# A change to a kernel

A Trainium2 kernel in raw Bass. Each change is traced through the code before it is run; then its result is given, and at the end why.

## The inputs

From the reference program:

~~~python
D_MODEL = 1024
BATCH = 1
SEQ = 1024
DEPTH = 1
DEC_BATCH = 8
DEC_SEQ = 1
PAST_LEN = 1024
PAGE_SIZE = 128
N_HEADS = 8
HEAD_DIM = 64
D_ATTN = N_HEADS * HEAD_DIM
IDX_HEADS = 4
IDX_DIM = 64
TOPK_MAX = 256
Q_BLOCK = 128
SSM_WIDTH = 512
GROUP_CH = 16
N_GROUPS = SSM_WIDTH // GROUP_CH
STATE_DIM = 64
D_FF = 2816
NORM_EPS = 1e-6
NEG_BIG = -1e30
PROJ_SIZES = (D_ATTN, D_ATTN, D_ATTN, IDX_HEADS * IDX_DIM, IDX_DIM, IDX_HEADS, SSM_WIDTH, 2 * D_MODEL)
PROJ_DIM = sum(PROJ_SIZES)
PROJ_SPLITS = [int(s) for s in np.cumsum(PROJ_SIZES)[:-1]]
kernel_name = "dsa_s5_gated_macaron_step"
~~~

The reference program's inputs, by name, type and shape:

~~~text
x_prompt: float32 [1, 1024, 1024]
x_sample: float32 [8, 1, 1024]
cache_k: float32 [1, 80, 128, 8, 64]
cache_v: float32 [1, 80, 128, 8, 64]
cache_kidx: float32 [1, 80, 128, 64]
state_ssm_re: float32 [1, 8, 32, 64]
state_ssm_im: float32 [1, 8, 32, 64]
page_table: int32 [8, 8]
g_ffn1: float32 [1, 1024]
w1_gate: float32 [1, 1024, 2816]
w1_up: float32 [1, 1024, 2816]
w1_down: float32 [1, 2816, 1024]
g_mix: float32 [1, 1024]
w_in: float32 [1, 1024, 4420]
a_re: float32 [1, 32, 64]
a_im: float32 [1, 32, 64]
log_dt: float32 [1, 32]
b_re: float32 [1, 32, 64, 16]
b_im: float32 [1, 32, 64, 16]
c_re: float32 [1, 32, 16, 64]
c_im: float32 [1, 32, 16, 64]
d_skip: float32 [1, 512]
w_glu: float32 [1, 512, 512]
b_glu: float32 [1, 512]
w_pa: float32 [1, 512, 1024]
w_pb: float32 [1, 512, 1024]
w_out: float32 [1, 1024, 1024]
g_ffn2: float32 [1, 1024]
w2_gate: float32 [1, 1024, 2816]
w2_up: float32 [1, 1024, 2816]
w2_down: float32 [1, 2816, 1024]
g_final: float32 [1024]
~~~

## The kernel

This version passes the check below. Parts that the changes do not touch are left out, as marked.

~~~python
from collections import namedtuple
from contextlib import ExitStack
import numpy as np
import concourse.bass as bass
from concourse import mybir
F32 = mybir.dt.float32
F32R = mybir.dt.float32r
I32 = mybir.dt.int32
U32 = mybir.dt.uint32
ALU = mybir.AluOpType
ACT = mybir.ActivationFunctionType
AX = mybir.AxisListType
P = 128
D = 1024
KD = D // P
TP, TS = 1024, 8
T = TP + TS
NCH = 3
CH = T // NCH
# ... lines 20 to 24 left out
class Space:
    pass
def record(name, fields):
# ... lines 28 to 34 stand in the diff
            if n >= 3:
                act.wait_ge(s.sum, s.was.sum + n - 2)
            nc.scalar.activation(m.sg[:, n % 3, :], m.x[:, k, cols(c)], ACT.Square).then_inc(s.sq, 1)
    squares(0)
# ... lines 39 to 44 stand in the diff
            n = c * KD + k
            act.wait_ge(s.xn, s.was.xn + n + 1)
            nc.scalar.activation(m.xn[:, k, 0, cols(c)], m.hf[:, n % 3, :], ACT.Copy).then_inc(s.hi, 1)
def norm_pe(nc, pe, m, s):
    for n in range(NCH * KD):
        c, k = divmod(n, KD)
        if c == 2 and k == 0:
            pe.wait_ge(s.var, s.was.var + 1)
# ... lines 53 to 55 left out
def norm_dve(nc, dve, m, s, gain):
    for c in range(NCH):
        dve.wait_ge(s.sum, s.was.sum + KD * (c + 1))
        nc.vector.tensor_scalar(m.rstd[:, 0, :], m.ps[:, 6 + c % 2, :CH], 1.0 / D, EPS, ALU.mult,
                                ALU.add).then_inc(s.var, 1)
        dve.wait_ge(s.std, s.was.std + c + 1)
        nc.vector.reciprocal(m.rstd[:, 2, :], m.rstd[:, 1, :]).then_inc(s.rs, 1)
        dve.wait_ge(s.rs, s.was.rs + c + 1)
        for k in range(KD):
            n = c * KD + k
            if n >= 3:
                dve.wait_ge(s.lo, s.was.lo + n - 2)
# ... lines 68 to 84 stand in the diff
                sp.wait_ge(s.wlo, s.was.wlo + 2 * f + half - 1)
            w = (w_gate, w_up)[half].rearrange("(k p) n -> p k n", p=P)
            sp.dma_start(m.wr[:, half, :].rearrange("p (k n) -> p k n", k=KD),
                         w[:, :, bass.ds(f * P, P)]).then_inc(s.wraw[half], 16)
    def down(p, skip_wait=False):
        for e in range(2):
# ... lines 91 to 97 stand in the diff
    with sp.Fori(0, (NPAIR - 1) // 2) as i:
        for q in range(2):
            p = 2 * i + 1 + q
# ... lines 101 to 112 stand in the diff
            if used:
                act.wait_ge(s.mul, s.was.mul + NCH * (f - 1) + c + 1)
            nc.scalar.activation(m.sg[:, c, :], m.ps[:, c, :CH], ACT.Silu).then_inc(s.silu, 1)
    def split_down(p, used=True):
        for e in range(2):
            act.wait_ge(s.draw[e], s.was.draw + 16 * (p + 1))
            if used:
                act.wait_ge(s.down, s.was.down + NCH * KD * p)
            nc.scalar.activation(m.dh[:, e, 0, :], m.dr[:, e, :], ACT.Copy).then_inc(s.dhi, 1)
    def pair(p, e0_used=True, last=False):
        f = 2 * p
# ... lines 124 to 145 stand in the diff
            nc.gpsimd.tensor_tensor(m.hh[:, slot, 1, cols(c)], m.hf[:, c, :],
                                    m.hh[:, slot, 0, cols(c)].bitcast(F32), ALU.subtract).then_inc(s.hlo, 1)
    def split_down(p):
        for e in range(2):
            pool.wait_ge(s.dhi, s.was.dhi + 2 * p + e + 1)
            nc.gpsimd.tensor_tensor(m.dh[:, e, 1, :], m.dr[:, e, :],
                                    m.dh[:, e, 0, :].bitcast(F32), ALU.subtract).then_inc(s.dlo, 1)
    def pair(p, par, last=False):
# ... lines 154 to 164 stand in the diff
        pair(2 * i + 2, 0)
    pair(NPAIR - 2, 1)
    pair(NPAIR - 1, 0, last=True)
def ffn_pe(nc, pe, m, s):
    def gate_up(f, e, used=True):
        pe.wait_ge(s.wlo, s.was.wlo + 2 * f + 2)
        for c in range(NCH):
            if not used:
# ... lines 173 to 183 left out
    def down(p, par, used=True):
# ... lines 185 to 211 left out
    down(NPAIR - 1, 0)
def ffn_dve(nc, dve, m, s):
    def hidden(f, slot, used=True, reuse=True):
# ... lines 215 to 220 stand in the diff
                                    ALU.mult).then_inc(s.mul, 1)
            dve.wait_ge(s.mul, s.was.mul + NCH * f + c + 1)
            nc.vector.tensor_copy(m.hh[:, slot, 0, cols(c)], m.hf[:, c, :]).then_inc(s.hhi, 1)
    def accumulate(p):
        for n in range(NCH * KD):
            o, c = divmod(n, NCH)
            dve.wait_ge(s.down, s.was.down + NCH * KD * p + n + 1)
# ... lines 228 to 247 left out
NORM_ADDS = dict(sq=NCH * KD, sum=NCH * KD, var=NCH, std=NCH, rs=NCH, xn=NCH * KD, hi=NCH * KD, lo=NCH * KD)
FFN_ADDS = dict(whi=2 * NF, wlo=2 * NF, gate=NCH * NF, up=NCH * NF, silu=NCH * NF, mul=NCH * NF, hhi=NCH * NF,
# ... lines 250 to 253 left out
    s["wraw"] = [sem(f"{name}_gate_landed"), sem(f"{name}_up_landed")]
    s["draw"] = [sem(f"{name}_down_even_landed"), sem(f"{name}_down_odd_landed")]
    return s
def after_uses(s, norms, ffns):
    was = {n: norms * c for n, c in NORM_ADDS.items()} | {n: ffns * c for n, c in FFN_ADDS.items()}
    return record("FfnSems", s | {"was": record("Counts", was)})
def ffn_memory(sb, m, name):
    m.wh = sb(f"{name}_weights_split", [P, 4, 2, KD * P], F32R)
    m.wr = sb(f"{name}_weights_raw", [P, 2, KD * P])
# ... lines 263 to 268 left out
N_HEADS, HD = 8, 64
D_ATTN = N_HEADS * HD
IDX_HEADS, IDX = 4, 64
TOPK = 256
SSM_W = 512
C_Q, C_K, C_V = 0, D_ATTN, 2 * D_ATTN
C_QI = 3 * D_ATTN
C_KI = C_QI + IDX_HEADS * IDX
C_U = C_KI + IDX + IDX_HEADS
C_G = C_U + SSM_W
NB = TP // P
NEG = -1e30
TAKEN = -3e38
GROUPS = (("ki", C_KI, IDX + IDX_HEADS, 1), ("qi", C_QI, P, 2), ("q", C_Q, P, 4), ("k", C_K, P, 4),
# ... lines 283 to 292 left out
def mix_memory(sb, m):
    m.qT = sb("q_T", [P, 4, T])
    m.kT = sb("k_T", [P, 4, T])
    m.qiT = sb("q_index_T", [P, 2, T])
    m.kiw = sb("k_index_and_weights_T", [P, T])
    m.ki2 = sb("k_index_T_high", [P, T])
    m.score = sb("scores", [P, SCORE_COLS])
    m.wi = sb("index_weights", [P, NB, IDX_HEADS])
    m.top8 = sb("top8", [P, 8])
    m.smp_i = sb("sample_index_rows", [TS, IDX_HEADS * IDX + IDX_HEADS])
    m.bias01 = sb("bias_of_first_blocks", [P, 2 * P])
def proj_memory(sb, m):
    m.ph = sb("in_weights_split", [P, 2, 2, KD * P], F32R)
    m.pr = sb("in_weights_raw", [P, 2, KD * P])
    m.tmp = sb("projected", [P, 2, T])
# ... lines 308 to 314 stand in the diff
        if units <= 2:
            for j in range(units):
                body(name, j, (f + j) % 2, f + j)
# ... lines 318 to 322 left out
def run_units(engine, body, after=lambda name: None):
    for name in each_unit(engine, body):
        after(name)
TOKEN_MAJOR = ("ki", "q", "k", "v", "u")
TMAJ_BEFORE = {}
_n = 0
for _name, _, _, _units in GROUPS:
    TMAJ_BEFORE[_name] = _n
# ... lines 331 to 360 stand in the diff
            act.wait_ge(s.score, IDX_HEADS * (NB - 2))
        for c in range(NCH):
            act.wait_ge(s.mm, NCH * u + c + 1)
            src = m.ps[:width, 3 * par + c, :CH]
            if name in ("q", "k"):
                to = m.qT if name == "q" else m.kT
                nc.scalar.activation(to[:, bass.ds(j, 1), cols(c)].rearrange("p a t -> p (a t)"), src, ACT.Copy)
# ... lines 368 to 376 left out
    def turn_out(name, j, par, u):
        width = IDX if name == "ki" else P
# ... lines 379 to 381 left out
        for half in range(2):
            act.wait_ge(s.tr, 3 * n + half + 1)
            if name == "u":
                dst = m.stage[:].rearrange("p b n -> p (b n)").rearrange("p (g r c) -> p g r c", g=8, r=8)
                dst = dst[:, :, 4 * half:4 * half + 4, :]
                src = m.ps[:, 6 + half, :].rearrange("p (r g c) -> p g r c", r=4, g=8)
            else:
                dst = m.stage[:, 4 * half:4 * half + 4, :width]
                src = m.ps[:, 6 + half, :].rearrange("p (b n) -> p b n", b=4)[:, :, :width]
# ... lines 391 to 401 left out
        act.dma_start(smp[:, c0], m.stage_s[:, :width]).then_inc(s.dram, 16)
    def after(name):
        if name == "ki":
            act.wait_ge(s.ev, NCH)
            act.dma_start(m.ki2[IDX:2 * IDX, :], m.kiw[0:IDX, :]).then_inc(s.ki_copied, 16)
            act.wait_ge(s.wi_T, 1)
            nc.scalar.activation(m.wi[:].rearrange("p b h -> p (b h)"), m.ps[:, 6, :NB * IDX_HEADS],
# ... lines 409 to 414 stand in the diff
            act.wait_ge(s.wi, 3)
            act.dma_start(o.qi_s, m.smp_i[:, :2 * P]).then_inc(s.smp_out, 16)
            act.dma_start(o.wi_s, m.smp_i[:, 2 * P:]).then_inc(s.smp_out, 16)
            for n, (b, h) in enumerate((b, h) for b in range(2, NB) for h in range(IDX_HEADS)):
                w = (b + 1) * P
                act.wait_ge(s.dots, n + 1)
                if n >= 2:
                    act.wait_ge(s.score, n - 1)
# ... lines 423 to 440 stand in the diff
        width = dict((g[0], g[2]) for g in GROUPS)[name]
        static = isinstance(u, int)
        pe.wait_ge(s.lo, u + 1)
        if not (static and u < 2):
            pe.wait_ge(s.ev, NCH * (u - 1))
        if name == "q":
            pe.wait_ge(s.relu, IDX_HEADS * (NB - 2))
# ... lines 448 to 458 left out
    def turn(name, j, par, u):
        width = IDX if name == "ki" else P
        n = u - FIRST[name] + TMAJ_BEFORE[name]
        src = m.kiw[:, :] if name == "ki" else m.tmp[:, par, :]
# ... lines 463 to 483 left out
    def after(name):
# ... lines 485 to 492 left out
        for n, (b, h) in enumerate((b, h) for b in range(2, NB) for h in range(IDX_HEADS)):
            lo = (h % 2) * IDX
# ... lines 495 to 497 left out
            for k0 in range(0, (b + 1) * P, 512):
                k1 = min(k0 + 512, (b + 1) * P)
                mm = nc.tensor.matmul(m.ps[:, 4 + 2 * (n % 2) + k0 // 512, :k1 - k0],
                                      m.qiT[lo:lo + IDX, h // 2, b * P:(b + 1) * P],
# ... lines 502 to 507 stand in the diff
        w = (b + 1) * P
        sc = m.score[:, SCORE_AT[b]:SCORE_AT[b] + w]
        dve.wait_ge(s.relu, n + 1)
        if h == 0:
            nc.vector.tensor_scalar(sc, m.tmp[:, n % 2, :w], m.wi[:, b, 0:1], None,
                                    ALU.mult).then_inc(s.score, 1)
        else:
            dve.wait_ge(s.score, n)
            nc.vector.scalar_tensor_tensor(out=sc, in0=m.tmp[:, n % 2, :w], scalar=m.wi[:, b, h:h + 1],
                                           in1=sc, op0=ALU.mult, op1=ALU.add).then_inc(s.score, 1)
    dve.wait_ge(s.score, IDX_HEADS * (NB - 2))
    for b in range(2, NB):
        diag = m.score[:, SCORE_AT[b] + b * P:SCORE_AT[b] + (b + 1) * P]
        nc.vector.tensor_tensor(diag, diag, m.bias01[:, P:], ALU.add).then_inc(s.chain, 1)
    dve.wait_ge(s.chain, NB - 2)
# ... lines 523 to 529 stand in the diff
    def issued(self, instruction):
        instruction.then_inc(self.sem, 1)
        self.n += 1
        return self.n
    def done(self, *instructions):
        for x in instructions:
            self.issued(x)
        self.engine.wait_ge(self.sem, self.n)
# ... lines 538 to 540 left out
def best_keys(nc, dve, steps, m, groups, k, work):
    V = nc.vector
# ... lines 543 to 546 left out
    found, cand, flip, bit, top, reach = (m.sel_i[:, q, :] for q in range(6))
# ... lines 548 to 616 left out
        steps.done(V.tensor_tensor_scan(out=place, data0=equal, data1=equal, initial=0.0, op0=ALU.add,
                                        op1=ALU.bypass))
        steps.done(V.scalar_tensor_tensor(out=equal, in0=place, scalar=need[:, q:q + 1], in1=equal,
                                          op0=ALU.is_le, op1=ALU.mult))
        steps.done(V.scalar_tensor_tensor(out=t, in0=t, scalar=lim, in1=equal, op0=ALU.is_gt, op1=ALU.add))
# ... lines 622 to 629 left out
def att_pe(nc, pe, m, s, samples):
    def qk(n):
        b, h = STEPS[n]
        lo = (h % 2) * HD
        if n >= 2:
            pe.wait_ge(s.biased, n - 1)
        for k0 in range(0, (b + 1) * P, 512):
            k1 = min(k0 + 512, (b + 1) * P)
# ... lines 638 to 650 left out
    def pv(n):
        b, h = STEPS[n]
        lo = (h % 2) * HD
# ... lines 654 to 670 left out
def att_dve(nc, dve, m, s, samples):
# ... lines 672 to 693 left out
    def low(n):
        b, h = STEPS[n]
        lo = (h % 2) * HD
# ... lines 697 to 709 left out
def att_act(nc, act, m, s, samples):
# ... lines 711 to 724 left out
    def high(n):
        b, h = STEPS[n]
        lo = (h % 2) * HD
# ... lines 728 to 739 left out
PAGE = 128
PAST = TP
# ... lines 742 to 756 stand in the diff
AT_OUT = AT_PV + PV_EVERY * TS
def smp_memory(sb, m):
    m.kidx = sb("past_k_index", [P, TS, PER_ROW, IDX])
    m.newi = sb("new_index_rows", [TS, IDX_HEADS + 1, IDX])
    m.sm8 = sb("new_small", [TS, 32 + IDX_HEADS * IDX])
def smp_views(m):
# ... lines 763 to 777 stand in the diff
    m.of = take(4 * TS).rearrange("p (j b) -> p j b", j=4)
# ... lines 779 to 785 stand in the diff
    rows = cache.rearrange("n (r q) c -> (n r) (q c)", q=PER_ROW)
# ... lines 787 to 794 stand in the diff
    sp.dma_start(m.newi[:, IDX_HEADS, :], o.ki_s).then_inc(s.small_out, 16)
    sp.dma_start(m.newi[:, :IDX_HEADS, :].rearrange("p h d -> p (h d)"), o.qi_s).then_inc(s.small_out, 16)
    sp.dma_start(m.sm8[:, 0:IDX_HEADS], o.wi_s).then_inc(s.small_out, 16)
    sp.wait_ge(s.ln_out, 1)
    sp.dma_start(o.ln_s, m.sm8[:, 16:24]).then_inc(s.small, 16)
    sp.wait_ge(s.small, 16)
    sp.dma_start(m.s64[:, 4, :], o.ln_s.rearrange("(a b) c -> a (b c)", a=1)
                 .to_broadcast([P, TS * N_HEADS])).then_inc(s.ln_in, 16)
def smp_pool(nc, pool, m, s, i):
    G = nc.gpsimd
    steps = Steps(pool, s.tree)
# ... lines 806 to 814 stand in the diff
        while n > 1:
# ... lines 816 to 823 stand in the diff
    pool.wait_ge(s.total, 1)
    G.partition_all_reduce(m.s64[:, 3, :], m.s64[:, 2, :], P, bass.bass_isa.ReduceOp.add).then_inc(s.pc, 1)
# ... lines 826 to 831 stand in the diff
        c[0] += 1
        ins.then_inc(s.c, 1)
        dve.wait_ge(s.c, c[0])
    V = nc.vector
    S = lambda n: m.s64[:, n, :]
    S2 = lambda n: m.s64[:, n, :].rearrange("p (b h) -> p b h", b=TS)
    by_page = [P, TS, PER_ROW, N_HEADS]
    per_head = lambda n: m.s64[:, n, :].rearrange("p (b a h) -> p b a h", b=TS, a=1).to_broadcast(by_page)
    def new_keys():
        dve.wait_ge(s.small_out, 96)
        ip = m.sm8[:, 32:].rearrange("p (h d) -> p h d", h=IDX_HEADS)
        link(V.tensor_tensor(ip, m.newi[:, :IDX_HEADS, :],
                             m.newi[:, IDX_HEADS:, :].to_broadcast([TS, IDX_HEADS, IDX]), ALU.mult))
        link(V.tensor_reduce(m.sm8[:, 4:8], ip, AX.X, ALU.add))
        link(V.tensor_scalar(m.sm8[:, 4:8], m.sm8[:, 4:8], 0.0, None, ALU.max))
        link(V.tensor_tensor(m.sm8[:, 4:8], m.sm8[:, 4:8], m.sm8[:, 0:4], ALU.mult))
# ... lines 848 to 872 stand in the diff
            dve.wait_ge(s.top, 2 * r + 1)
            V.match_replace(out=m.row, in_to_replace=m.sm8[:, 24:32], in_values=m.row,
                            imm_value=TAKEN).then_inc(s.top, 1)
            dve.wait_ge(s.top, 2 * r + 2)
    def mask():
        link(V.tensor_scalar(m.row, m.row, TAKEN / 2, NEG, ALU.is_gt, ALU.mult))
        dve.sem_inc(s.rows, 1)
        V.tensor_scalar(m.sm8[:, 16:24], m.sm8[:, 8:16], HD ** -0.5, m.row[:, NK - 1:NK], ALU.mult,
                        ALU.add).then_inc(s.ln_out, 1)
    def maxima():
# ... lines 883 to 890 left out
    def subtract():
# ... lines 892 to 897 left out
    def probabilities():
# ... lines 899 to 903 left out
        V.tensor_tensor(m.pn, m.s64[:TS, 5, :].rearrange("p (b h) -> p b h", b=TS),
                        m.ident[:TS, :TS, None].to_broadcast([TS, TS, N_HEADS]), ALU.mult).then_inc(s.ready, 1)
    def outputs():
        dve.wait_ge(s.vmm, TS)
        pv = m.ps[:, 7, P:P + 4 * TS * 2].rearrange("p (b j e) -> p j b e", j=4, e=2)
        for e in range(2):
            r = slice(64 * e, 64 * e + 64)
# ... lines 911 to 935 stand in the diff
            mm = nc.tensor.transpose(m.ps[:, 7, j * TS:(j + 1) * TS], m.row[:, j:NK - 1:PER_ROW],
                                     m.ident[:TS, :TS])
# ... lines 938 to 944 stand in the diff
            out = m.ps[:, 7, P + 8 * b + 2 * j:P + 8 * b + 2 * j + 2]
            for g in range(PER_ROW):
                nc.tensor.matmul(out, m.page[:, b % 2, g, j * P:(j + 1) * P], m.lg[:, b, g, 2 * j:2 * j + 2],
                                 start=(g == 0), stop=False)
            mm = nc.tensor.matmul(out, m.vnew[:, j * P:(j + 1) * P], m.pn[:, b, 2 * j:2 * j + 2],
# ... lines 950 to 958 stand in the diff
    return before
def smp_act(nc, act, m, s):
    def before(n):
        if n == AT_SOFT + 1:
            act.wait_ge(s.ready, 1)
            lg = m.lg.rearrange("p b j h -> p (b j h)")
            nc.scalar.activation(lg, lg, ACT.Exp).then_inc(s.exp, 1)
            nc.scalar.activation(m.s64[:, 5, :], m.s64[:, 5, :], ACT.Exp).then_inc(s.exp, 1)
    return before
NG, GC, NS = 32, 16, 64
L = 8
NCK = TP // L
NI = NG // 2
HI = NI // 2
# ... lines 973 to 1001 left out
    m.rows = sb("parameter_rows", [NI, 3, P])
# ... lines 1003 to 1056 left out
def ssm_act(nc, act, m, s):
# ... lines 1058 to 1095 left out
    for h in range(8):
        j, half = h // 2, h % 2
# ... lines 1098 to 1119 left out
    mm = nc.tensor.matmul
# ... lines 1121 to 1196 left out
        j, half = h // 2, h % 2
# ... lines 1198 to 1226 left out
def ssm_dve(nc, dve, m, s):
    V = nc.vector
    cnt = [0]
    def done(*ins):
        for x in ins:
            x.then_inc(s.c, 1)
        cnt[0] += len(ins)
        dve.wait_ge(s.c, cnt[0])
# ... lines 1235 to 1252 left out
    pr = lambda n: m.ps[:, 0, n * NI:(n + 1) * NI]
# ... lines 1254 to 1264 left out
    src = k("dti")
    for part in TWO_PI:
        done(V.scalar_tensor_tensor(out=k("r"), in0=k("n"), scalar=-part, in1=src, op0=ALU.mult, op1=ALU.add))
        src = k("r")
# ... lines 1269 to 1282 left out
        top = [x.to_broadcast([P, NI, n]) for x in pw(n, n + 1)]
# ... lines 1284 to 1295 left out
    sh = [P, NI, L, GC]
# ... lines 1297 to 1300 left out
    sh = [P, NI, L + 1, GC]
# ... lines 1302 to 1311 left out
    for h in range(2):
        il = slice(h * HI, (h + 1) * HI)
        E = lambda a, b: [m.E[:, q, :, a:b] for q in range(2)]
# ... lines 1315 to 1362 left out
    m.wh = sb("branch_weights_split", [P, 2, 2, KD * P], F32R)
    m.wr = sb("branch_weights_raw", [P, 2, KD * P])
# ... lines 1365 to 1391 left out
    def split(t):
        e = t % 2
        act.wait_ge((s.raw0, s.raw1)[e], 32 * (t // 2 + 1))
        if t >= 2:
            act.wait_ge(s.b, NCH * (t - 1))
        nc.scalar.activation(m.wh[:, e, 0, :], m.wr[:, e, :], ACT.Copy).then_inc(s.hi, 1)
# ... lines 1398 to 1414 left out
    def split(t):
        pool.wait_ge(s.hi, t + 1)
        nc.gpsimd.tensor_tensor(m.wh[:, t % 2, 1, :], m.wr[:, t % 2, :], m.wh[:, t % 2, 0, :].bitcast(F32),
                                ALU.subtract).then_inc(s.lo, 1)
# ... lines 1419 to 1484 left out
IO_SEMS = ("x_in0", "x_in1", "turned", "kept", "gain_in", "gain_T", "gains", "const", "sq", "sum", "var", "std",
# ... lines 1486 to 1491 left out
        rows = P if b < NB else TS
        if b >= 2:
            sp.wait_ge(s.turned, 2 * (b - 1))
        src = i.x_prompt[b * P:(b + 1) * P, :] if b < NB else i.x_sample
        sp.dma_start(m.xin[:rows, b % 2, :], src).then_inc((s.x_in0, s.x_in1)[b % 2], 16)
def in_pe(nc, pe, m, s):
# ... lines 1498 to 1500 left out
    for b in range(NB + 1):
        rows = P if b < NB else TS
# ... lines 1503 to 1512 left out
def in_act(nc, act, m, s):
    act.wait_ge(s.gain_T, 1)
    nc.scalar.activation(m.gains[:], m.ps[:, 7, :4 * KD], ACT.Copy).then_inc(s.gains, 1)
    for b in range(NB + 1):
        rows = P if b < NB else TS
# ... lines 1518 to 1529 left out
def fin_act(nc, act, m, s, o):
# ... lines 1531 to 1538 left out
    for b in range(NB + 1):
        rows = P if b < NB else TS
# ... lines 1541 to 1546 left out
def fin_pe(nc, pe, m, s):
# ... lines 1548 to 1556 left out
    for b in range(NB + 1):
        rows = P if b < NB else TS
# ... lines 1559 to 1577 left out
def fin_sp(nc, sp, m, s, i, o):
    for b in range(NB + 1):
        rows = P if b < NB else TS
        sp.wait_ge(s.staged, 2 * b + 2)
        dst = o.y_prompt[b * P:(b + 1) * P, :] if b < NB else o.y_sample
# ... lines 1583 to 1594 left out
def build_layer(nc, i, o):
    with ExitStack() as stack:
        def sem(name):
            return stack.enter_context(nc.semaphore(name))
# ... lines 1599 to 1610 left out
        base = Space()
# ... lines 1612 to 1623 left out
        base.ps = stack.enter_context(nc.psum_tensor("ps", [P, 8, 512], F32))
# ... lines 1625 to 1630 left out
        m_f1, m_f2, m_mix, m_out, m_fin = (space() for _ in range(5))
# ... lines 1632 to 1648 left out
        s_io = sems("io", IO_SEMS)
        s_ffn = ffn_sems(sem, "ffn")
        s_mix = sems("mix", MIX_SEMS)
# ... lines 1652 to 1655 left out
        s_f1, s_nm, s_f2 = after_uses(s_ffn, 0, 0), after_uses(s_ffn, 1, 1), after_uses(s_ffn, 2, 1)
# ... lines 1657 to 1662 left out
        def _(sp):
            in_sp(nc, sp, m_in, s_io, i)
            rows = PAGE // PER_ROW
            for j in range(N_PAGES):
                sp.dma_start(base.pages[rows * j:rows * (j + 1), :],
# ... lines 1668 to 1678 stand in the diff
            barrier(sp, 5)
            ssm_sp(nc, sp, m_ssm, s_ssm, i, o)
            barrier(sp, 6)
# ... lines 1682 to 1700 stand in the diff
            ssm_act(nc, act, m_ssm, s_ssm)
# ... lines 1702 to 1708 stand in the diff
        @block.vector
        def _(dve):
            nc.vector.memset(base.ones[:], 1.0).then_inc(s_io.const, 1)
            rows = PAGE // PER_ROW
            dve.wait_ge(s_io.table, 16 * N_PAGES)
            dve.wait_ge(s_io.iota, 1)
            steps = Steps(dve, s_io.steps)
# ... lines 1716 to 1738 left out
            fin_dve(nc, dve, m_fin, s_io)
        @block.gpsimd
        def _(pool):
            nc.gpsimd.memset(base.ident[:], 0.0).then_inc(s_io.const, 1)
            pool.wait_ge(s_io.const, 2)
            nc.gpsimd.affine_select(out=base.ident[:], in_=base.ident[:], compare_op=ALU.not_equal, fill=1.0,
# ... lines 1745 to 1751 stand in the diff
            pool.wait_ge(s_io.leave, 1)
            nc.gpsimd.affine_select(out=m_mix.bias01[:, P:], in_=m_mix.bias01[:, P:], compare_op=ALU.is_ge, fill=NEG,
                                    base=0, pattern=[[-1, P]], channel_multiplier=1)
# ... lines 1755 to 1761 stand in the diff
            smp_pool(nc, pool, m_mix, s_smp, i)
            barrier(pool, 5)
            ssm_pool(nc, pool, m_ssm, s_ssm)
# ... lines 1765 to 1771 stand in the diff
        def _(pe):
            in_pe(nc, pe, m_in, s_io)
            barrier(pe, 1)
            norm_pe(nc, pe, m_f1, s_f1)
            ffn_pe(nc, pe, m_f1, s_f1)
# ... lines 1777 to 1843 left out
    for name, shape in OUTS:
# ... lines 1845 to 1848 left out
~~~

## The check

Each version is built for the chip and then run in the instruction-level simulator with its race detector on. The run must end, and the outputs must be finite and agree with the reference within bounds. A version can fail by a data race, a semaphore race, a deadlock, NaN or inf, wrong values, a read of memory that it has not written, or a refusal by the build. The simulator fills memory that was never written with NaN and refuses most reads of bytes that still belong to an earlier tile.

## Change 1, to the kernel above

~~~diff
--- before.py
+++ after.py
@@ -28,7 +28,7 @@
     return namedtuple(name, list(fields))(**fields)
 def cols(c):
     return slice(c * CH, (c + 1) * CH)
-def norm_act(nc, act, m, s):
+def norm_act(nc, act, m, s, first_weights):
     def squares(c):
         for k in range(KD):
             n = c * KD + k
@@ -39,6 +39,8 @@
     for c in range(NCH):
         if c + 1 < NCH:
             squares(c + 1)
+        if c == 0:
+            first_weights()
         act.wait_ge(s.var, s.was.var + c + 1)
         nc.scalar.activation(m.rstd[:, 1, :], m.rstd[:, 0, :], ACT.Sqrt).then_inc(s.std, 1)
         for k in range(KD):
@@ -68,17 +70,14 @@
             nc.vector.scalar_tensor_tensor(out=m.hf[:, n % 3, :], in0=m.x[:, k, cols(c)],
                                            scalar=gain[:, k:k + 1], in1=m.rstd[:, 2, :],
                                            op0=ALU.mult, op1=ALU.mult).then_inc(s.xn, 1)
-def norm_pool(nc, pool, m, s):
+def norm_pool(nc, pool, m, s, first_weights):
+    first_weights()
     for n in range(NCH * KD):
         c, k = divmod(n, KD)
         pool.wait_ge(s.hi, s.was.hi + n + 1)
         nc.gpsimd.tensor_tensor(m.xn[:, k, 1, cols(c)], m.hf[:, n % 3, :],
                                 m.xn[:, k, 0, cols(c)].bitcast(F32), ALU.subtract).then_inc(s.lo, 1)
-def ffn_sp(nc, sp, m, s, w_gate, w_up, w_down, first_wait):
-    def load_unit(f, half, static):
-        u = 2 * f + half if static is None else static
-        w = (w_gate, w_up)[half]
-        return u, w
+def ffn_sp(nc, sp, m, s, w_gate, w_up, w_down):
     def gate_up(f, skip_wait=False):
         for half in range(2):
             if not skip_wait:
@@ -91,7 +90,6 @@
             if not skip_wait:
                 sp.wait_ge(s.dlo, s.was.dlo + 2 * p + e - 1)
             sp.dma_start(m.dr[:, e, :], w_down[bass.ds((2 * p + e) * P, P), :]).then_inc(s.draw[e], 16)
-    first_wait(sp)
     gate_up(0, True)
     gate_up(1)
     down(0, True)
@@ -101,12 +99,12 @@
             gate_up(2 * p)
             gate_up(2 * p + 1)
             down(p)
+def ffn_act_split(nc, act, m, s, f, e, half, used=True):
+    act.wait_ge(s.wraw[half], s.was.wraw + 16 * (f + 1))
+    if used:
+        act.wait_ge(s.up, s.was.up + NCH * (f - 1))
+    nc.scalar.activation(m.wh[:, 2 * e + half, 0, :], m.wr[:, half, :], ACT.Copy).then_inc(s.whi, 1)
 def ffn_act(nc, act, m, s):
-    def split_unit(f, e, half, used=True):
-        act.wait_ge(s.wraw[half], s.was.wraw + 16 * (f + 1))
-        if used:
-            act.wait_ge(s.up, s.was.up + NCH * (f - 1))
-        nc.scalar.activation(m.wh[:, 2 * e + half, 0, :], m.wr[:, half, :], ACT.Copy).then_inc(s.whi, 1)
     def silu(f, used=True):
         for c in range(NCH):
             act.wait_ge(s.gate, s.was.gate + NCH * f + c + 1)
@@ -124,22 +122,20 @@
         for e in range(2):
             if not (last and e):
                 for half in range(2):
-                    split_unit(f + e + 1, (e + 1) % 2, half, e0_used or e)
+                    ffn_act_split(nc, act, m, s, f + e + 1, (e + 1) % 2, half, e0_used or e)
             silu(f + e, e0_used or e)
         split_down(p, e0_used)
-    for half in range(2):
-        split_unit(0, 0, half, False)
     pair(0, False)
     with act.Fori(0, (NPAIR - 1) // 2 - 1) as i:
         pair(2 * i + 1)
         pair(2 * i + 2)
     pair(NPAIR - 2)
     pair(NPAIR - 1, last=True)
+def ffn_pool_split(nc, pool, m, s, f, e, half):
+    pool.wait_ge(s.whi, s.was.whi + 2 * f + half + 1)
+    nc.gpsimd.tensor_tensor(m.wh[:, 2 * e + half, 1, :], m.wr[:, half, :],
+                            m.wh[:, 2 * e + half, 0, :].bitcast(F32), ALU.subtract).then_inc(s.wlo, 1)
 def ffn_pool(nc, pool, m, s):
-    def split_unit(f, e, half):
-        pool.wait_ge(s.whi, s.was.whi + 2 * f + half + 1)
-        nc.gpsimd.tensor_tensor(m.wh[:, 2 * e + half, 1, :], m.wr[:, half, :],
-                                m.wh[:, 2 * e + half, 0, :].bitcast(F32), ALU.subtract).then_inc(s.wlo, 1)
     def hidden(f, slot):
         for c in range(NCH):
             pool.wait_ge(s.hhi, s.was.hhi + NCH * f + c + 1)
@@ -154,11 +150,9 @@
         for e in range(2):
             if not (last and e):
                 for half in range(2):
-                    split_unit(2 * p + e + 1, (e + 1) % 2, half)
+                    ffn_pool_split(nc, pool, m, s, 2 * p + e + 1, (e + 1) % 2, half)
             hidden(2 * p + e, 2 * par + e)
         split_down(p)
-    for half in range(2):
-        split_unit(0, 0, half)
     pair(0, 0)
     with pool.Fori(0, (NPAIR - 1) // 2 - 1) as i:
         pair(2 * i + 1, 1)
@@ -215,6 +209,8 @@
         for c in range(NCH):
             dve.wait_ge(s.silu, s.was.silu + NCH * f + c + 1)
             dve.wait_ge(s.up, s.was.up + NCH * f + c + 1)
+            if not used:
+                dve.wait_ge(s.lo, s.was.lo + NCH * KD)
             if used:
                 dve.wait_ge(s.hlo, s.was.hlo + NCH * (f - 1) + c + 1)
             nc.vector.tensor_tensor(m.hf[:, c, :], m.sg[:, c, :], m.ps[:, NCH + c, :CH],
@@ -308,7 +304,7 @@
     m.stage = sb("token_major", [P, 8, P])
     m.stage_s = sb("token_major_samples", [TS, P])
 MIX_SEMS = ("hi", "lo", "mm", "ev", "tr", "tev", "staged", "ki_copied", "wi_T", "wi", "smp_T", "smp_out", "dots", "relu",
-            "score", "chain", "steps", "gate_out", "dram", "raw0", "raw1")
+            "score", "chain", "steps", "gate_out", "dram", "bcast", "rows", "turned", "taken", "link", "raw0", "raw1")
 def each_unit(engine, body):
     for name, _, _, units in GROUPS:
         f = FIRST[name]
@@ -331,30 +327,31 @@
     if _name in TOKEN_MAJOR:
         _n += _units
 N_TMAJ = _n
-def proj_sp(nc, sp, m, s, w_in, o):
+def proj_sp(nc, sp, m, s, w_in, o, x_away):
     w = w_in.rearrange("(k p) n -> p k n", p=P)
     col = {g[0]: g[1] for g in GROUPS}
     raw = (s.raw0, s.raw1)
     def load(name, j, par, u):
+        if name == "qi" and j == 1:
+            x_away()
         width = dict((g[0], g[2]) for g in GROUPS)[name]
         if not (isinstance(u, int) and u < 2):
             sp.wait_ge(s.lo, u - 1)
         sp.dma_start(m.pr[:, par, :].rearrange("p (k n) -> p k n", k=KD)[:, :, :width],
                      w[:, :, bass.ds(j * P + col[name], width)]).then_inc(raw[par], 16)
     run_units(sp, load)
-def proj_act(nc, act, m, s, o):
-    raw = (s.raw0, s.raw1)
-    def split(u, par, width=P):
-        act.wait_ge(raw[par], 8 * (u - par) + 16)
-        if not (isinstance(u, int) and u < 2):
-            act.wait_ge(s.mm, NCH * (u - 1))
-        src = m.pr[:, par, :].rearrange("p (k n) -> p k n", k=KD)[:, :, :width]
-        dst = m.ph[:, par, 0, :].rearrange("p (k n) -> p k n", k=KD)[:, :, :width]
-        nc.scalar.activation(dst, src, ACT.Copy).then_inc(s.hi, 1)
+def proj_act_split(nc, act, m, s, u, par, width=P):
+    act.wait_ge((s.raw0, s.raw1)[par], 8 * (u - par) + 16)
+    if not (isinstance(u, int) and u < 2):
+        act.wait_ge(s.mm, NCH * (u - 1))
+    src = m.pr[:, par, :].rearrange("p (k n) -> p k n", k=KD)[:, :, :width]
+    dst = m.ph[:, par, 0, :].rearrange("p (k n) -> p k n", k=KD)[:, :, :width]
+    nc.scalar.activation(dst, src, ACT.Copy).then_inc(s.hi, 1)
+def proj_act(nc, act, m, s, s_io, o):
     def unit(name, j, par, u):
         width = dict((g[0], g[2]) for g in GROUPS)[name]
         if not (isinstance(u, int) and u == N_UNITS - 1):
-            split(u + 1, 1 - par)
+            proj_act_split(nc, act, m, s, u + 1, 1 - par)
         out = {"ki": lambda c: m.kiw[:width, cols(c)],
                "qi": lambda c: m.qiT[:, j, cols(c)]}.get(name, lambda c: m.tmp[:, par, cols(c)])
         if name == "q":
@@ -409,6 +406,12 @@
                                  ACT.Copy, scale=(IDX_HEADS * IDX) ** -0.5).then_inc(s.wi, 1)
             nc.scalar.activation(m.smp_i[:, 2 * P:], m.ps[:TS, 6, 2 * P:2 * P + IDX_HEADS],
                                  ACT.Copy, scale=(IDX_HEADS * IDX) ** -0.5).then_inc(s.wi, 1)
+        if name == "k":
+            act.wait_ge(s.smp_out, 32)
+            act.wait_ge(s_io.x_away, 16)
+            for dst, src in ((m.wib, o.wi_s), (m.qib, o.qi_s)):
+                act.dma_start(dst, src.rearrange("(a b) c -> a (b c)", a=1)
+                              .to_broadcast([P, dst.shape[1]])).then_inc(s.bcast, 16)
         if name == "qi":
             act.wait_ge(s.smp_T, 1)
             nc.scalar.activation(m.smp_i[:, :2 * P], m.ps[:TS, 7, :2 * P], ACT.Copy).then_inc(s.wi, 1)
@@ -423,18 +426,20 @@
                 nc.scalar.activation(m.tmp[:, n % 2, :w],
                                      m.ps[:, 4 + 2 * (n % 2):6 + 2 * (n % 2), :]
                                      .rearrange("p a n -> p (a n)")[:, :w], ACT.Relu).then_inc(s.relu, 1)
-    split(0, 0, IDX + IDX_HEADS)
     run_units(act, unit, after)
     act.wait_ge(s.dram, 32 * N_TMAJ)
     act.wait_ge(s.smp_out, 32)
     act.wait_ge(s.gate_out, 16 * 2 * KD)
+def proj_pool_split(nc, pool, m, s, name, par, u):
+    width = dict((g[0], g[2]) for g in GROUPS)[name]
+    pool.wait_ge(s.hi, u + 1)
+    v = [x.rearrange("p (k n) -> p k n", k=KD)[:, :, :width]
+         for x in (m.ph[:, par, 1, :], m.pr[:, par, :], m.ph[:, par, 0, :])]
+    nc.gpsimd.tensor_tensor(v[0], v[1], v[2].bitcast(F32), ALU.subtract).then_inc(s.lo, 1)
 def proj_pool(nc, pool, m, s):
     def unit(name, j, par, u):
-        width = dict((g[0], g[2]) for g in GROUPS)[name]
-        pool.wait_ge(s.hi, u + 1)
-        v = [x.rearrange("p (k n) -> p k n", k=KD)[:, :, :width]
-             for x in (m.ph[:, par, 1, :], m.pr[:, par, :], m.ph[:, par, 0, :])]
-        nc.gpsimd.tensor_tensor(v[0], v[1], v[2].bitcast(F32), ALU.subtract).then_inc(s.lo, 1)
+        if name != "ki":
+            proj_pool_split(nc, pool, m, s, name, par, u)
     run_units(pool, unit)
 def proj_pe(nc, pe, m, s, s_norm):
     def unit(name, j, par, u):
@@ -502,6 +507,7 @@
                                       keys[lo:lo + IDX, k0:k1], start=True, stop=True)
             mm.then_inc(s.dots, 1)
     run_units(pe, unit, after)
+    smp_pe_rows(nc, pe, m, s)
 def select_dve(nc, dve, m, s, s_io):
     dve.wait_ge(s.wi, 1)
     for n, (b, h) in enumerate((b, h) for b in range(2, NB) for h in range(IDX_HEADS)):
@@ -523,7 +529,8 @@
     dve.wait_ge(s_io.x_away, 16)
     tile = lambda b: m.score[:, SCORE_AT[b]:SCORE_AT[b] + (b + 1) * P]
     best_keys(nc, dve, Steps(dve, s.steps), m, ([tile(b) for b in (7, 4, 3)], [tile(b) for b in (6, 5, 2)]), TOPK,
-              m.x[:].rearrange("p k t -> p (k t)")[:, :2 * TP].rearrange("p (n w) -> p n w", n=2))
+              m.work)
+    smp_dve_scores(nc, dve, m, s, s_io)
 class Steps:
     def __init__(self, engine, sem):
         self.engine, self.sem, self.n = engine, sem, 0
@@ -742,15 +749,14 @@
 N_PAGES = PAST // PAGE
 PER_ROW = PAST // P
 NK = PAST + 1
-SMP_SEMS = ("small", "small_out", "bcast", "c", "pc", "tree",
-            "rows", "turned", "taken", "top", "found", "mask_T", "k0", "k1", "v0", "v1", "kdone", "ln_out", "ln_in",
+SMP_SEMS = ("small", "small_out", "qb_in", "ddots", "c", "pc", "tree",
+            "rows", "top", "found", "mask_T", "k0", "k1", "v0", "v1", "kdone", "ln_out", "ln_in",
             "peak", "exp", "total", "ready", "olo", "vmm")
 AT_NEW = 2
-AT_DOTS = AT_NEW + TS + 1
-AT_ROWS = AT_DOTS + 1
-AT_TOP = AT_ROWS + 1
+AT_TOP = AT_NEW + 1
 ROUNDS = 2
 AT_MASK = AT_TOP + TOPK // 8 // ROUNDS
+AT_KEYS = {6: 1, 11: 3, 15: 5, 19: 7}
 AT_SOFT = AT_MASK + 3
 AT_PV = AT_SOFT + 3
 PV_EVERY = 3
@@ -763,15 +769,17 @@
     x = m.x[:].rearrange("p k t -> p (k t)")
     m.page = x[:, :2 * PER_ROW * D_ATTN].rearrange("p (b j c) -> p b j c", b=2, j=PER_ROW)
     h = m.spare
+    ends = np.cumsum([2 * TP, TS * IDX_HEADS * IDX, PER_ROW * IDX_HEADS * IDX, TS * PER_ROW * IDX_HEADS,
+                      TS * PER_ROW, TS * IDX_HEADS]).tolist()
+    work, m.qib, m.iprod, dot, sk, m.wib = (x[:, a:b] for a, b in zip([0] + ends, ends))
+    m.work = work.rearrange("p (n w) -> p n w", n=2)
+    m.dot = dot.rearrange("p (b j h) -> p b j h", b=TS, j=PER_ROW)
+    m.sk = sk.rearrange("p (b j) -> p b j", b=TS)
     at = [0]
     def take(n, rows=P):
         at[0] += n
         return h[:rows, at[0] - n:at[0]]
     m.qb = take(TS * D_ATTN).rearrange("p (b c) -> p b c", b=TS)
-    m.iprod = take(PER_ROW * IDX_HEADS * IDX)
-    m.dot = take(TS * PER_ROW * IDX_HEADS).rearrange("p (b j h) -> p b j h", b=TS, j=PER_ROW)
-    m.sk = take(TS * PER_ROW).rearrange("p (b j) -> p b j", b=TS)
-    m.wib = take(TS * IDX_HEADS)
     m.kb = take(PER_ROW * TS).rearrange("p (j b) -> p j b", j=PER_ROW)
     m.lg = take(TS * PER_ROW * N_HEADS).rearrange("p (b j h) -> p b j h", b=TS, j=PER_ROW)
     m.s64 = take(8 * TS * N_HEADS).rearrange("p (n c) -> p n c", n=8)
@@ -779,7 +787,7 @@
     m.pn = take(TS * N_HEADS, TS).rearrange("p (b h) -> p b h", b=TS)
     m.vnew = take(D_ATTN, TS)
     assert at[0] <= KD * T
-    m.qib = m.qiT[:].rearrange("p j t -> p (j t)")[:, :TS * IDX_HEADS * IDX]
+    m.kprod = m.kidx[:].rearrange("p b j d -> p (b j d)")
     m.qkn = m.kiw[:TS, :2 * D_ATTN].rearrange("p (n c) -> p n c", n=2)
     m.row = m.ki2[:TS, :NK]
 def smp_load(pool, m, b, dst, cache, land):
@@ -787,8 +795,8 @@
     pool.indirect_dma_start(dst.rearrange("p q c -> p (q c)"), None, rows,
                             bass.IndirectOffsetOnAxis(ap=m.pages[:, b:b + 1].bitcast(U32), axis=0)).then_inc(land, 16)
 def smp_sp(nc, sp, m, s, i, o):
-    for dst, src in ((m.wib, o.wi_s), (m.qib, o.qi_s), (m.qb.rearrange("p b c -> p (b c)"), o.q_s)):
-        sp.dma_start(dst, src.rearrange("(a b) c -> a (b c)", a=1).to_broadcast([P, dst.shape[1]])).then_inc(s.bcast, 16)
+    sp.dma_start(m.qb.rearrange("p b c -> p (b c)"), o.q_s.rearrange("(a b) c -> a (b c)", a=1)
+                 .to_broadcast([P, TS * D_ATTN])).then_inc(s.qb_in, 16)
     sp.dma_start(m.qkn[:, 0, :], o.q_s).then_inc(s.small_out, 16)
     sp.dma_start(m.qkn[:, 1, :], o.k_s).then_inc(s.small_out, 16)
     sp.dma_start(m.vnew, o.v_s).then_inc(s.small_out, 16)
@@ -806,9 +814,9 @@
     page = lambda b: m.page[:, b % 2]
     for b in range(2):
         smp_load(pool, m, b, page(b), i.cache_k, (s.k0, s.k1)[b])
-    pool.wait_ge(s.bcast, 48)
-    for b in range(TS):
-        pool.wait_ge((s.k0, s.k1)[b % 2], 16 * (b // 2 + 1))
+    pool.wait_ge(s.qb_in, 16)
+    for b in range(0, TS, 2):
+        pool.wait_ge(s.k0, 16 * (b // 2 + 1))
         steps.done(G.tensor_tensor(page(b), page(b), m.qb[:, b:b + 1, :].to_broadcast([P, PER_ROW, D_ATTN]), ALU.mult))
         by_head = page(b).rearrange("p q (h d) -> p q h d", h=N_HEADS)
         n = HD // 2
@@ -816,8 +824,11 @@
             steps.done(G.tensor_tensor(by_head[:, :, :, :n], by_head[:, :, :, :n], by_head[:, :, :, n:2 * n], ALU.add))
             n //= 2
         steps.done(G.tensor_tensor(m.lg[:, b, :, :, None], by_head[:, :, :, :1], by_head[:, :, :, 1:2], ALU.add))
-        nxt, cache, land = (b + 2, i.cache_k, (s.k0, s.k1)) if b + 2 < TS else (b + 2 - TS, i.cache_v, (s.v0, s.v1))
-        smp_load(pool, m, nxt, page(b), cache, land[b % 2])
+        for n in (b, b + 1):
+            if n > b:
+                pool.wait_ge(s.ddots, b // 2 + 1)
+            nxt, cache, land = (n + 2, i.cache_k, (s.k0, s.k1)) if n + 2 < TS else (n + 2 - TS, i.cache_v, (s.v0, s.v1))
+            smp_load(pool, m, nxt, page(n), cache, land[n % 2])
     pool.sem_inc(s.kdone, 1)
     pool.wait_ge(s.peak, 1)
     G.partition_all_reduce(m.s64[:, 1, :], m.s64[:, 0, :], P, bass.bass_isa.ReduceOp.max).then_inc(s.pc, 1)
@@ -826,6 +837,33 @@
     for b in range(2, TS):
         pool.wait_ge(s.vmm, b - 1)
         smp_load(pool, m, b, page(b), i.cache_v, (s.v0, s.v1)[b % 2])
+def smp_dve_scores(nc, dve, m, s, s_io):
+    V = nc.vector
+    steps = Steps(dve, s.link)
+    dve.wait_ge(s_io.ki_in, 16 * TS)
+    dve.wait_ge(s.bcast, 32)
+    sh = [P, PER_ROW, IDX_HEADS, IDX]
+    prod = m.iprod.rearrange("p (q h d) -> p q h d", q=PER_ROW, h=IDX_HEADS)
+    for b in range(TS):
+        q = m.qib[:, b * IDX_HEADS * IDX:(b + 1) * IDX_HEADS * IDX].rearrange("p (a h d) -> p a h d", a=1, h=IDX_HEADS)
+        steps.done(V.tensor_tensor(prod, m.kidx[:, b, :, None, :].to_broadcast(sh), q.to_broadcast(sh), ALU.mult))
+        steps.done(V.tensor_reduce(m.dot[:, b], prod, AX.X, ALU.add))
+    steps.done(V.tensor_scalar(m.dot, m.dot, 0.0, None, ALU.max))
+    steps.done(V.tensor_tensor(m.dot, m.dot, m.wib.rearrange("p (b a h) -> p b a h", b=TS, a=1)
+                               .to_broadcast([P, TS, PER_ROW, IDX_HEADS]), ALU.mult))
+    V.tensor_reduce(m.sk, m.dot, AX.X, ALU.add).then_inc(s.rows, 1)
+    for r in range(2):
+        dve.wait_ge(s.turned, r + 1)
+        V.tensor_copy(m.row[:, :NK - 1].rearrange("s (p q) -> s q p", q=PER_ROW)[:, 4 * r:4 * r + 4, :],
+                      m.ps[:TS, 7, :].rearrange("s (q p) -> s q p", q=4)).then_inc(s.taken, 1)
+def smp_pe_rows(nc, pe, m, s):
+    pe.wait_ge(s.rows, 1)
+    for r in range(2):
+        if r:
+            pe.wait_ge(s.taken, 1)
+        for j in range(4 * r, 4 * r + 4):
+            mm = nc.tensor.transpose(m.ps[:TS, 7, (j % 4) * P:(j % 4 + 1) * P], m.sk[:, :, j], m.ident[:])
+        mm.then_inc(s.turned, 1)
 def smp_dve(nc, dve, m, s):
     c = [0]
     def link(ins):
@@ -848,25 +886,15 @@
         link(V.tensor_reduce(m.row[:, NK - 1:NK], m.sm8[:, 4:8], AX.X, ALU.add))
         link(V.tensor_tensor(m.qkn[:, 0, :], m.qkn[:, 0, :], m.qkn[:, 1, :], ALU.mult))
         link(V.tensor_reduce(m.sm8[:, 8:16], m.qkn[:, 0, :].rearrange("p (h d) -> p h d", h=N_HEADS), AX.X, ALU.add))
-    def index_dots(b):
-        if b == 0:
-            dve.wait_ge(s.bcast, 48)
-        sh = [P, PER_ROW, IDX_HEADS, IDX]
-        ip = m.iprod.rearrange("p (q h d) -> p q h d", q=PER_ROW, h=IDX_HEADS)
-        q = m.qib[:, b * IDX_HEADS * IDX:(b + 1) * IDX_HEADS * IDX].rearrange("p (a h d) -> p a h d", a=1, h=IDX_HEADS)
-        link(V.tensor_tensor(ip, m.kidx[:, b, :, None, :].to_broadcast(sh), q.to_broadcast(sh), ALU.mult))
-        link(V.tensor_reduce(m.dot[:, b], ip, AX.X, ALU.add))
-    def index_scores():
-        link(V.tensor_scalar(m.dot, m.dot, 0.0, None, ALU.max))
-        link(V.tensor_tensor(m.dot, m.dot, m.wib.rearrange("p (b a h) -> p b a h", b=TS, a=1)
-                             .to_broadcast([P, TS, PER_ROW, IDX_HEADS]), ALU.mult))
-        V.tensor_reduce(m.sk, m.dot, AX.X, ALU.add).then_inc(s.rows, 1)
-    def take_rows():
-        for r in range(2):
-            dve.wait_ge(s.turned, r + 1)
-            V.tensor_copy(m.row[:, :NK - 1].rearrange("s (p q) -> s q p", q=PER_ROW)[:, 4 * r:4 * r + 4, :],
-                          m.ps[:TS, 7, :].rearrange("s (q p) -> s q p", q=4)).then_inc(s.taken, 1)
-        dve.wait_ge(s.taken, 2)
+    def key_dots(b):
+        dve.wait_ge(s.k1, 16 * (b // 2 + 1))
+        if b == 1:
+            dve.wait_ge(s.qb_in, 16)
+        page = m.page[:, 1]
+        prod = m.kprod.rearrange("p (q c) -> p q c", q=PER_ROW)
+        V.tensor_tensor(prod, page, m.qb[:, b:b + 1, :].to_broadcast([P, PER_ROW, D_ATTN]), ALU.mult).then_inc(s.ddots, 1)
+        dve.wait_ge(s.ddots, b // 2 + 1)
+        link(V.tensor_reduce(m.lg[:, b], prod.rearrange("p q (h d) -> p q h d", h=N_HEADS), AX.X, ALU.add))
     def select(n):
         for r in range((n - AT_TOP) * ROUNDS, (n - AT_TOP + 1) * ROUNDS):
             V.max(m.sm8[:, 24:32], m.row).then_inc(s.top, 1)
@@ -911,25 +939,17 @@
             link(V.tensor_copy(m.of[r], pv[r, :, :, e]))
         link(V.tensor_copy(m.xn[:, :4, 0, TP:T], m.of))
         V.tensor_tensor(m.xn[:, :4, 1, TP:T], m.of, m.xn[:, :4, 0, TP:T].bitcast(F32), ALU.subtract).then_inc(s.olo, 1)
-    stages = {AT_NEW: new_keys, AT_DOTS: index_scores, AT_ROWS: take_rows, AT_MASK: mask, AT_SOFT: maxima,
+    stages = {AT_NEW: new_keys, AT_MASK: mask, AT_SOFT: maxima,
               AT_SOFT + 1: subtract, AT_SOFT + 2: totals, AT_PV: probabilities, AT_OUT: outputs}
     def before(n):
         if n in stages:
             stages[n]()
         elif AT_TOP <= n < AT_MASK:
             select(n)
-        elif AT_NEW < n <= AT_NEW + TS:
-            index_dots(n - AT_NEW - 1)
+        if n in AT_KEYS:
+            key_dots(AT_KEYS[n])
     return before
 def smp_pe(nc, pe, m, s):
-    def rows():
-        pe.wait_ge(s.rows, 1)
-        for r in range(2):
-            if r:
-                pe.wait_ge(s.taken, 1)
-            for j in range(4 * r, 4 * r + 4):
-                mm = nc.tensor.transpose(m.ps[:TS, 7, (j % 4) * P:(j % 4 + 1) * P], m.sk[:, :, j], m.ident[:])
-            mm.then_inc(s.turned, 1)
     def biases():
         pe.wait_ge(s.rows, 2)
         for j in range(PER_ROW):
@@ -938,7 +958,6 @@
         mm.then_inc(s.mask_T, 1)
     def values(b):
         if b == 0:
-            pe.wait_ge(s.taken, 2)
             pe.wait_ge(s.ready, 2)
         pe.wait_ge((s.v0, s.v1)[b % 2], 16 * (b // 2 + 1))
         for j in range(4):
@@ -950,9 +969,7 @@
                                   start=False, stop=True)
         mm.then_inc(s.vmm, 1)
     def before(n):
-        if n == AT_ROWS:
-            rows()
-        elif n == AT_MASK:
+        if n == AT_MASK:
             biases()
         elif AT_PV <= n < AT_OUT and (n - AT_PV) % PV_EVERY == 0:
             values((n - AT_PV) // PV_EVERY)
@@ -1668,11 +1685,11 @@
                              i.page_table[:, j:j + 1].rearrange("b a -> a b").to_broadcast([rows, TS]),
                              allow_slow_non_contiguous=True).then_inc(s_io.table, 16)
             barrier(sp, 1)
-            ffn_sp(nc, sp, m_f1, s_f1, i.w1_gate, i.w1_up, i.w1_down, lambda e: None)
+            ffn_sp(nc, sp, m_f1, s_f1, i.w1_gate, i.w1_up, i.w1_down)
             barrier(sp, 2)
             barrier(sp, 3)
-            sp.dma_start(o.x_away, base.x[:].rearrange("p k t -> p (k t)")).then_inc(s_io.x_away, 16)
-            proj_sp(nc, sp, m_mix, s_mix, i.w_in, o)
+            proj_sp(nc, sp, m_mix, s_mix, i.w_in, o, lambda: sp.dma_start(
+                o.x_away, base.x[:].rearrange("p k t -> p (k t)")).then_inc(s_io.x_away, 16))
             barrier(sp, 4)
             sp.dma_start(m_mix.v[:], o.token_major["v"][0]).then_inc(s_att.v_in, 16)
             smp_sp(nc, sp, m_mix, s_smp, i, o)
@@ -1682,19 +1699,20 @@
             out_sp(nc, sp, m_out, s_out, i, o, lambda: sp.dma_start(
                 base.x[:].rearrange("p k t -> p (k t)"), o.x_away).then_inc(s_io.x_back, 16))
             barrier(sp, 7)
-            ffn_sp(nc, sp, m_f2, s_f2, i.w2_gate, i.w2_up, i.w2_down, lambda e: None)
+            ffn_sp(nc, sp, m_f2, s_f2, i.w2_gate, i.w2_up, i.w2_down)
             barrier(sp, 8)
             fin_sp(nc, sp, m_fin, s_io, i, o)
         @block.scalar
         def _(act):
             in_act(nc, act, m_in, s_io)
             barrier(act, 1)
-            norm_act(nc, act, m_f1, s_f1)
+            norm_act(nc, act, m_f1, s_f1, lambda: [
+                ffn_act_split(nc, act, m_f1, s_f1, 0, 0, half, False) for half in range(2)])
             ffn_act(nc, act, m_f1, s_f1)
             barrier(act, 2)
             barrier(act, 3)
-            norm_act(nc, act, m_mix, s_nm)
-            proj_act(nc, act, m_mix, s_mix, o)
+            norm_act(nc, act, m_mix, s_nm, lambda: proj_act_split(nc, act, m_mix, s_mix, 0, 0, IDX + IDX_HEADS))
+            proj_act(nc, act, m_mix, s_mix, s_io, o)
             barrier(act, 4)
             att_act(nc, act, m_mix, s_att, smp_act(nc, act, m_mix, s_smp))
             barrier(act, 5)
@@ -1702,7 +1720,8 @@
             barrier(act, 6)
             out_act(nc, act, m_out, s_out)
             barrier(act, 7)
-            norm_act(nc, act, m_f2, s_f2)
+            norm_act(nc, act, m_f2, s_f2, lambda: [
+                ffn_act_split(nc, act, m_f2, s_f2, 0, 0, half, False) for half in range(2)])
             ffn_act(nc, act, m_f2, s_f2)
             barrier(act, 8)
             fin_act(nc, act, m_fin, s_io, o)
@@ -1745,7 +1764,8 @@
                                     base=0, pattern=[[-1, P]], channel_multiplier=1).then_inc(s_io.const, 3)
             nc.gpsimd.iota(base.row_in_page[:], [[0, 1]], base=0, channel_multiplier=1).then_inc(s_io.iota, 1)
             barrier(pool, 1)
-            norm_pool(nc, pool, m_f1, s_f1)
+            norm_pool(nc, pool, m_f1, s_f1, lambda: [
+                ffn_pool_split(nc, pool, m_f1, s_f1, 0, 0, half) for half in range(2)])
             ffn_pool(nc, pool, m_f1, s_f1)
             barrier(pool, 2)
             nc.gpsimd.memset(m_mix.bias01[:], 0.0).then_inc(s_io.leave, 1)
@@ -1755,7 +1775,7 @@
             barrier(pool, 3)
             for b in range(TS):
                 smp_load(pool, m_mix, b, m_mix.kidx[:, b], i.cache_kidx, s_io.ki_in)
-            norm_pool(nc, pool, m_mix, s_nm)
+            norm_pool(nc, pool, m_mix, s_nm, lambda: proj_pool_split(nc, pool, m_mix, s_mix, "ki", 0, 0))
             proj_pool(nc, pool, m_mix, s_mix)
             pool.wait_ge(s_io.ki_in, 16 * TS)
             barrier(pool, 4)
@@ -1765,7 +1785,8 @@
             barrier(pool, 6)
             out_pool(nc, pool, m_out, s_out)
             barrier(pool, 7)
-            norm_pool(nc, pool, m_f2, s_f2)
+            norm_pool(nc, pool, m_f2, s_f2, lambda: [
+                ffn_pool_split(nc, pool, m_f2, s_f2, 0, 0, half) for half in range(2)])
             ffn_pool(nc, pool, m_f2, s_f2)
             barrier(pool, 8)
         @block.tensor
~~~

### Trace

1. Hunks in the diff's order.
   - `norm_act` and `norm_pool` take `first_weights`. `ffn_sp` drops `load_unit` and `first_wait`.
   - `ffn_act_split` and `ffn_pool_split` become top-level. Unit 0 of `m.wh` moves into the norm.
   - FFN `hidden` gains a wait on `s.lo` when `not used`.
   - `MIX_SEMS` gains bcast, rows, turned, taken, link.
   - `proj_sp` issues `x_away` at the load of qi, j = 1. `proj_act_split` and `proj_pool_split` run their first trip in the norm.
   - Act's `after("k")` broadcasts `o.wi_s` and `o.qi_s` into parts of x.
   - `smp_pe_rows` (bank 7) and `smp_dve_scores` run in the projection phase.
   - `SMP_SEMS` loses bcast, turned, taken and gains qb_in, ddots; it keeps rows. `AT_*` shift; `AT_KEYS` appears.
   - `smp_views` puts work, qib, iprod, dot, sk, wib in x; `kprod` views kidx.
   - Pool takes even key pages, DVE's `key_dots` the odd ones. Index stages and PE's `rows()` leave the attention hooks.
   - Call sites follow.

2. FFN first weights: can the early split block the norm? Act does `squares(0)`, `squares(1)`, then waits `s.wraw[half]` for 16. SP issues those loads without a wait after barrier 1. `squares` n = 15 needs sum 14; PE waits for var only at c == 2, and DVE supplies the first var after sum 8. Act then raises whi to 1 and 2; Pool waits for exactly 1 and 2 before raising wlo. DVE's `xn` at n = 3 needs lo 1, which Pool gives after its splits. No circle forms.

3. Previously Pool's wlo came after all its norm subtractions. Who now protects `m.hf`? DVE's first hidden writes `m.hf[:, c, :]`, and the added `dve.wait_ge(s.lo, s.was.lo + NCH * KD)` waits for all 24 subtractions. For the low half of `m.xn`, PE has `if not used:` with its body among the omitted lines; that body cannot be judged here. The printed part shows no fault.

4. Projection first unit: `proj_act_split` for u = 0 waits raw0 for 8*0+16 = 16; Pool waits hi 1 and raises lo to 1. `run_units` on Pool skips the subtraction only for "ki", which has one unit, so lo counts remain u + 1. Unit 1 in act waits raw1 for 8*(1-1)+16 = 16. PE's wait for the norm's low half would lie in omitted lines 448 to 458.

5. The x region: offsets are work 0–2048, qib 2048–4096, iprod 4096–6144, dot 6144–6400, sk 6400–6464, wib 6464–6496, inside 8256 columns. Who may still read x when the broadcasts write it? Act waits `s_io.x_away` for 16, so the save has landed. The norm's DVE reads of x precede `s.xn`, which act has waited for through n = 23. DVE's own work area waits for `x_away` too and is disjoint from qib and wib. The source rows are covered by `act.wait_ge(s.smp_out, 32)`. The Trainium skill's DMA page says full completion counts mean that the data landed; both bcast DMAs must finish for 32, which DVE waits for.

6. Can `x_away` be issued too late? It sits before the load of unit 2, which waits lo 1, already given in the norm. Act's wait in `after("k")` comes later. It closes.

7. `smp_dve_scores`: kidx is covered by ki_in 128, eight loads of 16. For each b, the product and reduce are separated by `steps.done` on `s.link`. The final reduce raises mix rows to 1. PE waits rows 1, transposes four [128, 8] slices into bank 7, and raises turned to 1; DVE copies and raises taken to 1; PE then writes the second four. Is bank 7 free? The last token-major unit is followed by gate units, whose PE waits on `s.ev` depend on act's later copies, and the Trainium skill's PSUM page calls ScalarE's queue strict FIFO. So act's bank 7 reads are over. `m.row` is rows 0–7 of ki2, whereas the DMA-filled index keys are rows 64–127.

8. Page loads overwrite qib, dot and sk only from `smp_pool`, after barrier 4. DVE has consumed turned 2 before that barrier, so the transposes of sk are over.

9. `key_dots`: n = 6, 11, 15, 19 serve b = 1, 3, 5, 7. It waits k1 for 16, 32, 48, 64. Pool, having finished b = 0, loads page 2 into slot 0, waits ddots 1, then loads page 3 into slot 1. DVE raises ddots to 1 after reading page 1. The last pair waits ddots 4, given at b = 7. The product goes to `kprod`, 4096 columns = 8*8*64, whose kidx reads ended before barrier 4. Operands are SBUF and legal for VectorE.

10. Stage numbers: AT_TOP = 3, AT_MASK = 3 + 32/2 = 19, AT_SOFT = 22. Selection runs at n = 3 to 18. At n = 19 DVE runs `mask()` and then `key_dots(7)`, because the latter is now a separate `if`.

11. Semaphores with moved users: turned and taken are gone from `SMP_SEMS`; the old `pe.wait_ge(s.taken, 2)` in `values` is gone and so is `take_rows`. What of rows? Before, `index_scores` did `.then_inc(s.rows, 1)` and `mask` did `dve.sem_inc(s.rows, 1)`, both on the sample set, total 2. Now the first increment is in `smp_dve_scores(nc, dve, m, s, s_io)`, called from `select_dve` with the mix set, whose tuple has its own "rows". `SMP_SEMS` still lists "rows", and `smp_act`, `smp_pool`, `smp_dve` get `s_smp`.

12. Follow the sample rows: 0 at the start, 1 after `mask` at n = 19. PE's `biases` at the same n still reads `pe.wait_ge(s.rows, 2)`. Is another increment visible? `maxima`, `subtract` and `totals` have omitted lines, but the old count was already exactly 2 from the two known sources. `maxima` at n = 22 would in any case come after `mask_T`, which only `biases` raises, if it adds the transposed mask. No printed increment supplies the second count.

13. Consequence: PE stops at n = 19, never raises `mask_T`, and issues no later attention matmuls. DVE and act run out of scores within a few steps, Pool waits for `peak`, and barrier 5 is never filled. It does not depend on timing. Could the two sets share one semaphore? `s_mix = sems("mix", MIX_SEMS)` is a named set; the sample set's creation is omitted, yet its tuple names rows separately.

14. Weighing: no earlier race or illegal operand was found in the printed lines. The omitted PE norm waits are a lesser risk. The certain fault is the sample `rows` wait for 2 with only 1 increment left, so the run is expected to hang in the attention phase at PE's mask transposes.

Verdict before the run: it deadlocks (chance of passing: 4 in 100).

### Result

The version deadlocked.

~~~text
DeadlockException: Deadlock detected!
simulate(): machine quiescent with 30 timeline(s) still parked — deadlock:
  core 0 I-11771: parked on SemWait { wait: SyncWait { sync_type: semaphore, id: 195, ant_name: Some("smp_rows"), wait_mode: sem_ge_imm, wait_value: Some(2), wait_reg: None }, receive_overhead_ns: 29 }
  core 0 I-1990: parked on SemWait { wait: SyncWait { sync_type: semaphore, id: 179, ant_name: Some("att_neg"), wait_mode: sem_ge_imm, wait_value: Some(20), wait_reg: None }, receive_overhead_ns: 8 }
[cut]
~~~

## Trying a fix

Steps 11 to 13 found this fault: in the message's first parked line `smp_rows` waits for 2, and only the raise in `mask` is left. `att_neg` at 20 is the second line; the rest is cut. The same move dropped DVE's wait for `s.taken` at 2, so `select` reads `m.row` without it.

~~~diff
--- before.py
+++ after.py
@@ -857,4 +857,5 @@
         V.tensor_copy(m.row[:, :NK - 1].rearrange("s (p q) -> s q p", q=PER_ROW)[:, 4 * r:4 * r + 4, :],
                       m.ps[:TS, 7, :].rearrange("s (q p) -> s q p", q=4)).then_inc(s.taken, 1)
+    dve.wait_ge(s.taken, 2)
 def smp_pe_rows(nc, pe, m, s):
     pe.wait_ge(s.rows, 1)
@@ -952,5 +953,5 @@
 def smp_pe(nc, pe, m, s):
     def biases():
-        pe.wait_ge(s.rows, 2)
+        pe.wait_ge(s.rows, 1)
         for j in range(PER_ROW):
             mm = nc.tensor.transpose(m.ps[:, 7, j * TS:(j + 1) * TS], m.row[:, j:NK - 1:PER_ROW],
~~~

The sample `rows` reaches 1 only after `link` has waited for the mask write, so PE's wait for 1 still covers `m.row`. The restored wait for `taken` at 2 closes on DVE's own two copies, and no engine has to answer it. No memory is added. The remaining risk is a fault that the deadlock hid: the new page order with `s.ddots`, or a norm wait on a left-out line. The printed counts for both agree, so a pass is likely. Chance of passing: 80 in 100.

The patched version passed the check.

The run confirms that a `smp_rows` threshold of 1 ends the deadlock; the patched version was not run on a chip. The patch cures the fault and keeps the change. The need of the restored wait for `taken` is unproven: the `link` waits in `new_keys` follow both copies in DVE's queue before `select`.

## Why change 1 failed

A cumulative wait must not exceed the increments that its own semaphore still receives. The rule comes from the code's own count. Before the change, `index_scores` and `mask` both raised the sample set, so a threshold of 2 stood for both stages. The moved stage raises the mix set's own "rows" instead.

A chip would hang too; the debugging page of the Trainium skill lists unsatisfiable semaphore waits as a cause of hangs.

The trace in hindsight. The verdict was right. Steps 11 and 12 decided it by following `rows` into two semaphore sets, and the message confirms that no unseen line supplied the missing count.

Step 2 is false in one number: "`squares` n = 15 needs sum 14". By `act.wait_ge(s.sum, s.was.sum + n - 2)` it needs 13; the absence of a circle stands.

Step 7's claim that bank 7 is free leaned on left-out group and PE lines. Step 12's remark on `maxima` was a guess about omitted lines. Steps 3 and 4 left PE's waits for the low halves open. The patched version leaves those lines as they were and passed, which settles these doubts for the check. Step 11 noted that `take_rows` was gone, but did not ask what its wait for `taken` at 2 had ordered.

To carry over. When a stage that increments a semaphore moves to a function that gets another semaphore set, recount what is left on the old one and compare it with every remaining cumulative wait, here `biases` waiting for 2.
